# A change to a kernel

A Trainium2 kernel in raw Bass. Each change is traced through the code before it is run; then its result is given, and at the end why.

## The inputs

From the reference program:

~~~python
D_MODEL = 1024
BATCH = 1
SEQ = 2048
DEPTH = 1
DEC_BATCH = 8
DEC_SEQ = 4
PAST_LEN = 1024
PAGE_SIZE = 128
HEAD_DIM = 64
HEADS_PER_GROUP = 4
WINDOWS = (128, 512, 2048)
DILATIONS = (1, 4, 16)
N_HEADS = HEADS_PER_GROUP * len(WINDOWS)
ATTN_W = N_HEADS * HEAD_DIM
ATTN_OUT_W = HEADS_PER_GROUP * HEAD_DIM
BLOCK = 128
POOL_WINDOWS = (2, 4, 8, 16)
POOL_GROUPS = len(POOL_WINDOWS)
POOL_GW = 128
POOL_W = POOL_GROUPS * POOL_GW
POOL_STATE = max(POOL_WINDOWS) - 1
N_EXPERT_GROUPS = 4
EXPERTS_PER_GROUP = 8
N_EXPERTS = N_EXPERT_GROUPS * EXPERTS_PER_GROUP
TOP_K = 2
D_EXPERT = 512
MOE_BLOCK = 128
IN_W = 3 * ATTN_W + POOL_W + 2 * D_MODEL
NEG = -1e30
EPS = 1e-6
kernel_name = "hybrid_dilated_pool_hmoe_step"
_drawn_inputs = setup_inputs
def setup_inputs(seed: int = 0) -> dict:
    key = jax.random.key(seed)
    ks = iter(jax.random.split(key, 32))
    def nrm(shape, scale=1.0):
        return jax.random.normal(next(ks), shape, jnp.float32) * scale
    inp = {}
    inp['x_prompt'] = nrm((BATCH, SEQ, D_MODEL))
    inp['x_sample'] = nrm((DEC_BATCH, DEC_SEQ, D_MODEL))
    for w in WINDOWS:
        lb = min(w, PAST_LEN)
        inp['cache_k_w%d' % w] = nrm((DEC_BATCH, lb, HEADS_PER_GROUP, HEAD_DIM))
        inp['cache_v_w%d' % w] = nrm((DEC_BATCH, lb, HEADS_PER_GROUP, HEAD_DIM))
    inp['state_pool'] = nrm((DEC_BATCH, POOL_STATE, POOL_W))
    inp['ln1'] = 1.0 + nrm((D_MODEL,), 0.02)
    inp['w_in'] = nrm((D_MODEL, IN_W), D_MODEL ** -0.5)
    inp['q_gain'] = 1.0 + nrm((N_HEADS, HEAD_DIM), 0.02)
    inp['k_gain'] = 1.0 + nrm((N_HEADS, HEAD_DIM), 0.02)
    inp['pool_lin'] = nrm((POOL_GROUPS, POOL_GW, POOL_GW), POOL_GW ** -0.5)
    inp['pool_scale'] = 1.0 + nrm((POOL_W,), 0.02)
    inp['w_pa'] = nrm((ATTN_OUT_W, D_MODEL), ATTN_OUT_W ** -0.5)
    inp['w_pb'] = nrm((POOL_W, D_MODEL), POOL_W ** -0.5)
    inp['w_o'] = nrm((D_MODEL, D_MODEL), D_MODEL ** -0.5)
    inp['ln2'] = 1.0 + nrm((D_MODEL,), 0.02)
    inp['w_rg'] = nrm((D_MODEL, N_EXPERT_GROUPS), D_MODEL ** -0.5)
    inp['b_rg'] = nrm((N_EXPERT_GROUPS,), 0.01)
    inp['w_re'] = nrm((D_MODEL, N_EXPERTS), D_MODEL ** -0.5)
    inp['b_re'] = nrm((N_EXPERTS,), 0.01)
    inp['w_gate'] = nrm((N_EXPERTS, D_MODEL, D_EXPERT), D_MODEL ** -0.5)
    inp['w_up'] = nrm((N_EXPERTS, D_MODEL, D_EXPERT), D_MODEL ** -0.5)
    inp['w_down'] = nrm((N_EXPERTS, D_EXPERT, D_MODEL), D_EXPERT ** -0.5)
    return inp
def setup_inputs(seed=0):
    import zlib
    import numpy as np
    out = dict(_drawn_inputs(seed))
    spreads = {}
    factors = {'q_gain': 6.253,
     'k_gain': 2.842,
     'pool_scale': 3.072,
     'b_rg': 17.379,
     'ln2': 3.197,
     'b_re': 8.0}
    for name, (base, spread) in spreads.items():
        noise = np.random.default_rng([zlib.crc32(name.encode()), seed]).standard_normal(out[name].shape)
        drawn = base * np.exp(spread * noise) if base else spread * noise
        out[name] = __import__('jax').numpy.asarray(drawn.astype(out[name].dtype))
    for name, factor in factors.items():
        out[name] = (out[name] * factor).astype(out[name].dtype)
    return out
~~~

## The kernel

This version passes the check below. Parts that the changes do not touch are left out, as marked.

~~~python
from contextlib import ExitStack
import concourse.bass as bass
from concourse import mybir
F32 = mybir.dt.float32
F32R = mybir.dt.float32r
I32 = mybir.dt.int32
U32 = mybir.dt.uint32
ACT = mybir.ActivationFunctionType
ALU = mybir.AluOpType
AX = mybir.AxisListType
P = 128
D = 1024
# ... lines 13 to 15 left out
TILES = SEQ // P + 1
ROWS = TILES * P
HD, HG = 64, 4
GW = HG * HD
NG = 3
# ... lines 21 to 25 left out
PW = 512
PG = 4
# ... lines 28 to 37 left out
def by_twos(eng, n, body, peeled=1):
    for t in range(2 * peeled):
        body(t, t % 2, t // 2)
    if n // 2 > peeled:
        with eng.Fori(peeled, n // 2) as j:
            body(j * 2, 0, j)
            body(j * 2 + 1, 1, j)
    if n % 2:
        body(n - 1, 0, n // 2)
def rows(t):
    return bass.ds(t * P, P)
def wait_apart(eng, sem, count, done):
    if not isinstance(count, int) or count > 0:
        eng.wait_ge(*done)
        eng.wait_ge(sem, count)
class Memory:
    def __init__(self, nc, ctx, stage):
        self.nc, self.ctx, self.stage, self.sems = nc, ctx, stage, []
    def sb(self, name, shape, dt=F32):
        return self.ctx.enter_context(self.nc.sbuf_tensor(f"{self.stage}_{name}", shape, dt))
    def ps(self, name, shape, dt=F32):
        return self.ctx.enter_context(self.nc.psum_tensor(f"{self.stage}_{name}", shape, dt))
    def sem(self, name):
        self.sems.append(self.ctx.enter_context(self.nc.semaphore(f"{self.stage}_{name}")))
        return self.sems[-1]
    def pool_sem(self, name):
        self.sems.append(self.nc.alloc_semaphore(f"{self.stage}_{name}"))
        return self.sems[-1]
# ... lines 66 to 70 left out
def norm_and_turn(nc, x, ln1, ident_in, xT):
    with ExitStack() as ctx:
# ... lines 73 to 78 left out
        ident = m.sb("ident", [P, P])
# ... lines 80 to 83 left out
        turned = m.ps("turned", [P, 2, 2, 512])
# ... lines 85 to 92 left out
        hi_done = m.sem("hi_done")
        lo_done = m.sem("lo_done")
        stored = [m.pool_sem(f"stored{s}") for s in range(2)]
        block = m.block()
        @block.sync
        def _(sp):
            sp.dma_start(lnrow[:, :], ln1[None, :].partition_broadcast(P)).then_inc(consts_in, 16)
            sp.dma_start(ident[:, :], ident_in).then_inc(consts_in, 16)
            def load(t, s, k):
                if not (isinstance(t, int) and t < 2):
                    sp.wait_ge(normed, t - 1)
                sp.dma_start(xin[:, s, :], x[rows(t), :]).then_inc(x_in[s], 16)
            by_twos(sp, TILES, load)
        @block.gpsimd
        def _(pool):
            pool.memset(eps[:, :], EPS).then_inc(eps_set, 1)
            def store(t, s, k):
                pool.wait_ge(lo_done, t + 1)
# ... lines 111 to 115 left out
        def _(act):
            act.wait_ge(eps_set, 1)
            def root(t, s, k):
# ... lines 119 to 123 left out
                act.activation(rms[:, s:s + 1], ss[:, s:s + 1], ACT.Sqrt, bias=eps[:, 0:1],
                               scale=1.0 / D).then_inc(rooted, 1)
            def step(t, s, k):
# ... lines 127 to 131 left out
                act.activation(split[:, s, 0, :].rearrange("p (b n) -> p b n", b=2), turned[:, s, :, :],
                               ACT.Copy).then_inc(hi_done, 1)
# ... lines 134 to 136 left out
        def _(dve):
            dve.wait_ge(consts_in, 32)
            def norm(t, s):
# ... lines 140 to 144 left out
                dve.scalar_tensor_tensor(xn[:, s, :], xin[:, s, :], rstd[:, s:s + 1], lnrow[:, :],
                                         ALU.mult, ALU.mult).then_inc(normed, 1)
            def step(t, s, k):
                if not (isinstance(t, int) and t == TILES - 1):
                    norm(t + 1, 1 - s)
                dve.wait_ge(hi_done, t + 1)
                dve.tensor_tensor(split[:, s, 1, :].rearrange("p (b n) -> p b n", b=2), turned[:, s, :, :],
                                  split[:, s, 0, :].bitcast(F32).rearrange("p (b n) -> p b n", b=2),
                                  ALU.subtract).then_inc(lo_done, 1)
# ... lines 154 to 156 left out
        def _(pe):
            pe.wait_ge(consts_in, 32)
            def step(t, s, k):
                pe.wait_ge(normed, t + 1)
                if not (isinstance(t, int) and t < 2):
                    pe.wait_ge(lo_done, t - 1)
# ... lines 163 to 167 left out
def project(nc, xT, w_in, q_gain, k_gain, z, kept):
# ... lines 169 to 172 left out
    with ExitStack() as ctx:
# ... lines 174 to 188 left out
        w_loaded = [m.pool_sem(f"w_loaded{c}") for c in range(KC)]
# ... lines 190 to 193 left out
        products = m.sem("products")
# ... lines 195 to 201 left out
        stored = [m.pool_sem(f"stored{s}") for s in range(2)]
# ... lines 203 to 206 left out
        def _(sp):
            sp.dma_start(gain[:, 0, :], q_gain.rearrange("h d -> (h d)")[None, :].partition_broadcast(P)).then_inc(consts_in, 16)
            sp.dma_start(gain[:, 1, :], k_gain.rearrange("h d -> (h d)")[None, :].partition_broadcast(P)).then_inc(consts_in, 16)
            for g in range(len(groups)):
                def load(t, s, k, g=g):
                    before = g * TILES + t
                    if not (isinstance(t, int) and t < 2):
                        sp.wait_ge(products, before - 1)
                    elif g and t < 2:
                        sp.wait_ge(products, g * TILES)
                    sp.dma_start(xs[:, s, :, :, :].bitcast(F32), xT[t]).then_inc(x_loaded[s], 16)
                    if not (isinstance(t, int) and t == TILES - 1):
                        dst, src = kept[g]
                        sp.dma_start(dst[bass.ds(k, 1), s], src[bass.ds(k, 1), s]).then_inc(copied, 16)
# ... lines 221 to 223 left out
        def _(pool):
# ... lines 225 to 232 left out
            for g in range(len(groups)):
                if g + 1 < len(groups):
                    load_w(g + 1)
                def store(t, s, k, g=g):
                    pool.wait_ge(ready, g * TILES + t + 1)
                    pool.dma_start(z[groups[g][0]][rows(t), :], out[:, s, 0:width(g)]).then_inc(stored[s], 16)
# ... lines 239 to 245 left out
        def _(act):
            def split_w(g, c, wait):
                w = width(g)
                act.wait_ge(wait, 16 * (g + 1))
                act.activation(w_hi[g % 2][:, c, 0:w], w_raw[:, c, 0:w], ACT.Copy).then_inc(w_hi_done, 1)
# ... lines 251 to 253 left out
            for g, (name, _, nb) in enumerate(groups):
                def tile(t, s, k, g=g, name=name, nb=nb):
                    n = g * TILES + t
                    act.wait_ge(products, n + 1)
                    if name in "qk":
# ... lines 259 to 261 left out
                        act.activation(rms[:, :], ss[:, :], ACT.Sqrt, bias=eps[:, 0:1], scale=1.0 / HD).then_inc(rooted, 1)
                    else:
                        slot_free(act, g, t, s, k)
                        act.activation(out[:, s, 0:2 * nb].rearrange("p (b n) -> p b n", b=2), acc[:, s, :, 0:nb],
                                       ACT.Sigmoid if name in ("ga", "gb") else ACT.Copy).then_inc(ready, 1)
# ... lines 267 to 271 left out
        def _(dve):
            def split_w(g, c):
                w = width(g)
                dve.wait_ge(w_hi_done, KC * g + c + 1)
                dve.tensor_tensor(w_lo[g % 2][:, c, 0:w], w_raw[:, c, 0:w], w_hi[g % 2][:, c, 0:w].bitcast(F32),
                                  ALU.subtract).then_inc(w_lo_done, 1)
# ... lines 278 to 280 left out
            for g, (name, _, nb) in enumerate(groups):
                def tile(t, s, k, g=g, nb=nb):
# ... lines 283 to 295 left out
                    dve.tensor_tensor(out[:, s, 0:AW], out[:, s, 0:AW], gain[:, g, :], ALU.mult).then_inc(ready, 1)
# ... lines 297 to 302 left out
        def _(pe):
            for g, (name, _, nb) in enumerate(groups):
                hi, lo = w_hi[g % 2], w_lo[g % 2]
                pe.wait_ge(w_lo_done, KC * (g + 1))
                def tile(t, s, k, g=g, nb=nb, hi=hi, lo=lo):
# ... lines 308 to 318 left out
                    last.then_inc(products, 1)
                by_twos(pe, TILES, tile)
def wait(eng, sem, count):
    if not isinstance(count, int) or count > 0:
        eng.wait_ge(sem, count)
def by_fours(eng, n, body, peel_last=False):
    for s in range(4):
        body(s, s, 0)
    with eng.Fori(1, n // 4 - peel_last) as j:
        for s in range(4):
            body(j * 4 + s, s, j)
    if peel_last:
        for s in range(4):
            body(n - 4 + s, s, n // 4 - 1)
def prompt_attention(nc, z, att, ident_in, bias_in):
    NB = SEQ // P
    steps = NB * NG
    with ExitStack() as ctx:
        m = Memory(nc, ctx, "attn")
        ident = m.sb("ident", [P, P])
# ... lines 339 to 345 left out
        pr = m.sb("pr", [P, 2, HG, 2 * P])
# ... lines 347 to 349 left out
        ps_turn = m.ps("turn", [P, 2, 512])
# ... lines 351 to 368 left out
        stored = [m.pool_sem(f"stored{s}") for s in range(4)]
# ... lines 370 to 390 left out
        def _(sp):
            sp.dma_start(ident[:, :], ident_in).then_inc(consts_in, 16)
            sp.dma_start(bias[:, :, :, :], bias_in[0:NG + 1].rearrange("g p h k -> p g h k")).then_inc(consts_in, 16)
            sp.dma_start(bias1[:, :, :], bias_in[NG + 1]).then_inc(consts_in, 16)
            def load(g, n, s, j, i):
                r, own, former = place(g, i)
                wait(sp, qk_turned, n - 3)
                wait_apart(sp, weighted, n - 3, (consts_in, 48))
                qv, kv, vv = view("q", g), view("k", g), view("v", g)
                sp.dma_start(q[:, s, :], qv[r, bass.ds(own, P), :]).then_inc(qk_in[s], 16)
                sp.dma_start(k[:, s, 1, :], kv[r, bass.ds(own, P), :]).then_inc(qk_in[s], 16)
                sp.dma_start(v[:, s, 1, :], vv[r, bass.ds(own, P), :]).then_inc(v_in[s], 16)
                sp.dma_start(k[:, s, 0, :], kv[r, bass.ds(former, P), :]).then_inc(qk_in[s], 16)
                sp.dma_start(v[:, s, 0, :], vv[r, bass.ds(former, P), :]).then_inc(v_in[s], 16)
            all_blocks(sp, load)
# ... lines 406 to 416 left out
        def _(pe):
            def turn_qk(g, n, s, j):
# ... lines 419 to 421 left out
                for x, part in enumerate(parts):
                    last = pe.transpose(ps_turn[:, x // 3, (x % 3) * P:(x % 3 + 1) * P], part, ident[:, :])
                last.then_inc(qk_turned, 1)
            def scores(g, n, s):
                pe.wait_ge(qk_copied, n + 1)
                wait(pe, biased, n)
                for h in range(HG):
                    lo = HD * (h % 2)
                    for b in range(2 - nk(g), 2):
                        last = pe.matmul(ps_sc[:, SEAT[h], b * P:(b + 1) * P], qkT[lo:lo + HD, s % 2, h // 2, :],
                                         qkT[lo:lo + HD, s % 2, 2 + 2 * b + h // 2, :], start=True, stop=True)
                last.then_inc(scored, 1)
            def turn_p(g, n, s):
# ... lines 435 to 437 left out
                for h in range(HG):
                    for b in range(2 - nk(g), 2):
                        last = pe.transpose(ps_prT[:, SEAT[h], b, :], pr[:, s % 2, SEAT[h], b * P:(b + 1) * P], ident[:, :])
# ... lines 441 to 453 left out
            def step(g, n, s, j, i):
# ... lines 455 to 459 left out
                scores(g, n, s)
# ... lines 461 to 466 left out
            for n in (steps - 2, steps - 1):
                turn_p(NG - 1, n, n % 4)
                weigh_v(NG - 1, n, n % 4, n // 4)
        @block.vector
        def _(dve):
# ... lines 472 to 480 left out
            def step(g, n, s, j, i):
# ... lines 482 to 486 left out
                if g == 0 and isinstance(i, int) and i == 0:
                    table = bias[:, NG, :, :]
# ... lines 489 to 492 left out
                dve.scalar_tensor_tensor(sc[:, s % 2, :, b * P:2 * P], ps_sc[:, :, b * P:2 * P], HD ** -0.5,
                                         table, ALU.mult, ALU.add).then_inc(biased, 1)
# ... lines 495 to 499 left out
                dve.tensor_scalar(nmax[:, s, :], out[:, s, :, HD], -1.0, None, ALU.mult).then_inc(negated, 1)
# ... lines 501 to 503 left out
            for n in (steps - 2, steps - 1):
                copy_p(NG - 1, n, n % 4)
                copy_o(n, n % 4)
        @block.scalar
        def _(act):
            def copy_p(g, n, s):
# ... lines 510 to 512 left out
                act.activation(prT[:, s % 2, 0:2, b:2, :], ps_prT[:, 0:2, b:2, :], ACT.Copy).then_inc(p_copied_act, 1)
            def copy_qk(n, s):
                act.wait_ge(qk_turned, n + 1)
                wait(act, scored, n - 1)
                act.activation(qkT[:, s % 2, :, :].rearrange("p (a x) n -> p a (x n)", a=2), ps_turn[:, :, 0:3 * P],
                               ACT.Copy).then_inc(qk_copied, 1)
            copy_qk(0, 0)
            def step(g, n, s, j, i):
# ... lines 521 to 527 left out
                for h in range(HG):
                    act.activation(pr[:, s % 2, SEAT[h], b * P:2 * P], sc[:, s % 2, SEAT[h], b * P:2 * P], ACT.Exp,
                                   bias=nmax[:, s, h:h + 1], accum_out=out[:, s, h, HD + 1:HD + 2]).then_inc(exped, 1)
            all_blocks(act, step)
            for n in (steps - 2, steps - 1):
                copy_p(NG - 1, n, n % 4)
def sample_and_pooling(nc, z, att, caches_kv, joined, sbias_in, state, pool_lin, pool_scale, ident_in, inv_count_in, poolT):
# ... lines 535 to 538 left out
    with ExitStack() as ctx:
        m = Memory(nc, ctx, "mean")
        q = m.sb("q", [P, NG, HD])
        keys = m.sb("keys", [P, P + 1, HD])
        values = m.sb("values", [P, P + 1, HD])
        prod = m.sb("prod", [P, (P + 1) * HD])
        sbias = m.sb("sbias", [P, NG, P + 1])
# ... lines 546 to 548 left out
        att_out = m.sb("att_out", [P, NG, HD + 2])
# ... lines 550 to 552 left out
        k_in = m.sem("k_in")
        v_in = m.sem("v_in")
        k_read = m.sem("k_read")
        steps = m.sem("steps")
        negated = m.sem("negated")
        exped = m.sem("exped")
        v_read = m.sem("v_read")
# ... lines 560 to 567 stand in the diff
        esums = m.sb("esums", [P, 2, DEC_B, EXT])
        zT = m.sb("zT", [P, PG, ROWS])
        head = m.sb("head", [P, PG, PAD])
        inv = m.sb("inv", [P, PG, PAD])
        lin = m.sb("lin", [P, PG, P])
        scale = m.sb("scale", [P, PG])
        res_hi = m.sb("res_hi", [P, 2, 512], F32R)
        res_lo = m.sb("res_lo", [P, 2, 512], F32R)
        ps_turn = m.ps("turn", [P, 2, PG, P])
        ps_lin = m.ps("lin_ps", [P, 2, 512])
# ... lines 578 to 584 stand in the diff
        mixed = m.sem("mixed")
        mapped = m.sem("mapped")
        hi_done = m.sem("hi_done")
        lo_done = m.sem("lo_done")
        hi_stored = [m.sem(f"hi_stored{s}") for s in range(2)]
        lo_stored = [m.pool_sem(f"lo_stored{s}") for s in range(2)]
        block = m.block()
        chunks = [(c, min(c + 512, ROWS)) for c in range(0, ROWS, 512)]
        jobs = [(g, a, b) for g in range(PG) for a, b in chunks]
# ... lines 594 to 596 left out
            return DEC_B + (HG if g else 0)
        seen = {g: 16 * sum(n_dmas(x) for x in ORDER[:o + 1]) for o, g in enumerate(ORDER)}
        @block.sync
        def _(sp):
            sp.dma_start(ident[:, :], ident_in).then_inc(consts_in, 16)
            sp.dma_start(inv[:, :, :], inv_count_in).then_inc(consts_in, 16)
            sp.dma_start(lin[:, :, :], pool_lin.rearrange("g c d -> c g d")).then_inc(consts_in, 16)
# ... lines 604 to 609 stand in the diff
            for g in range(NG):
                for h in range(HG):
                    sp.dma_start(q[h::HG, g, :], new_rows("q", g)[h]).then_inc(q_in, 16)
            for o, g in enumerate(ORDER):
                n = LB[g] // DIL[g]
                if g == 0:
                    sp.wait_ge(joined_sem, 64)
                for i, (name, to, sem, used) in enumerate((("k", keys, k_in, k_read), ("v", values, v_in, v_read))):
                    wait(sp, used, o)
                    for b in range(DEC_B):
                        src = joined[i][b] if g == 0 else caches_kv[g][i][b]
                        rows_ = n + 1 if g == 0 else n
                        win = bass.AP(src.tensor, src.offset, [[HD, DEC_S * HG], [DIL[g] * GW, rows_], [1, HD]])
                        sp.dma_start(to[b * 16:(b + 1) * 16, 0:rows_, :], win).then_inc(sem, 16)
                    if g > 0:
                        for h in range(HG):
                            sp.dma_start(to[h::HG, n, :], new_rows(name, g)[h]).then_inc(sem, 16)
            for n, (g, a, b) in enumerate(jobs):
                sp.wait_ge(hi_done, n + 1)
                sp.dma_start(poolT[a // P:b // P, :, 0, g, :].rearrange("t p n -> p t n"),
                             res_hi[:, n % 2, 0:b - a].bitcast(F32).rearrange("p (t n) -> p t n", n=P)).then_inc(hi_stored[n % 2], 16)
            for o, g in enumerate(ORDER):
                sp.wait_ge(attended, o + 1)
                flat = att[g].rearrange("r (h e) -> (r h) e", e=HD + 2)
                for c in range(HG):
                    lo = SEQ * HG + c * P
                    sp.dma_start(flat[lo:lo + P, :], att_out[:, g, :]).then_inc(att_stored, 16)
            sp.wait_ge(att_stored, 16 * NG * HG)
            for s in range(2):
                sp.wait_ge(hi_stored[s], 16 * len(jobs) // 2)
        @block.gpsimd
# ... lines 641 to 650 stand in the diff
                               res_lo[:, n % 2, 0:b - a].bitcast(F32).rearrange("p (t n) -> p t n", n=P)).then_inc(lo_stored[n % 2], 16)
            for s in range(2):
                pool.wait_ge(lo_stored[s], 16 * len(jobs) // 2)
# ... lines 654 to 666 stand in the diff
            for g in range(PG):
                last = pe.transpose(ps_turn[:, 1, g, 0:rows_], st[0:rows_, g * P:(g + 1) * P], ident[0:rows_, 0:rows_])
            last.then_inc(turned, 1)
            for n, (g, a, b) in enumerate(jobs):
                pe.wait_ge(mixed, g + 1)
                wait(pe, lo_done, n - 1)
                pe.matmul(ps_lin[:, n % 2, 0:b - a], lin[:, g, :], zT[:, g, a:b], start=True, stop=True).then_inc(mapped, 1)
        @block.scalar
        def _(act):
            def exponentials(o):
                n = LB[ORDER[o]] // DIL[ORDER[o]] + 1
                act.wait_ge(negated, o + 1)
                act.activation(ex[:, 0:n], sc[:, 0:n], ACT.Exp, bias=nmax[:, 0:1],
                               accum_out=att_out[:, ORDER[o], HD + 1:HD + 2]).then_inc(exped, 1)
            def copy(t, s, k):
                act.wait_ge(turned, t + 1)
                act.activation(uT[:, :, bass.ds(t * P + PAD, P)], ps_turn[:, s, :, :], ACT.Copy).then_inc(copied, 1)
# ... lines 684 to 687 left out
            copy(SEQ // P - 1, 1, 0)
            act.wait_ge(turned, TILES)
            for g in range(PG):
                last = act.activation(ext[:, g, :, PSTATE:EXT], ps_turn[:, 0, g, 0:NS].rearrange("p (b s) -> p b s", b=DEC_B), ACT.Copy)
            last.then_inc(copied, 1)
            act.wait_ge(turned, TILES + 1)
            for g in range(PG):
# ... lines 695 to 717 stand in the diff
                dve.scalar_tensor_tensor(sc[:, 0:n], sc[:, 0:n], HD ** -0.5, sbias[:, g, 0:n], ALU.mult, ALU.add).then_inc(steps, 1)
                dve.wait_ge(steps, 3 * o + 2)
# ... lines 720 to 734 stand in the diff
                n_own += 1
                ins.then_inc(own, 1)
# ... lines 737 to 743 stand in the diff
                for level in range(g + 1):
                    d = 1 << level
                    dst, edst = sums[:, level % 2, :], esums[:, level % 2, :, :]
                    lo = 2 * d - 1
                    own_step(dve.tensor_tensor(dst[:, lo:W], src[:, lo:W], src[:, lo - d:W - d], ALU.add))
                    own_step(dve.tensor_tensor(edst[:, :, lo:EXT], esrc[:, :, lo:EXT], esrc[:, :, lo - d:EXT - d], ALU.add))
                    dve.wait_ge(own, n_own)
                    src, esrc = dst, edst
                w = 2 << g
                own_step(dve.tensor_tensor(head[:, g, :], src[:, PAD:2 * PAD], inv[:, g, :], ALU.mult))
                own_step(dve.scalar_tensor_tensor(zT[:, g, 0:SEQ], src[:, PAD:W], 1.0 / w, uT[:, g, PAD:W], ALU.mult, ALU.subtract))
                own_step(dve.scalar_tensor_tensor(zT[:, g, SEQ:SEQ + NS].rearrange("p (b s) -> p b s", b=DEC_B), esrc[:, :, PSTATE:EXT], 1.0 / w,
# ... lines 756 to 769 stand in the diff
        m = Memory(nc, ctx, "merge")
        KA, KP = GW // P, PW // P
        KW = KA + KP + KC
        w_raw = m.sb("w_raw", [P, 2, D])
        w_hi = m.sb("w_hi", [P, KW, D], F32R)
        w_lo = m.sb("w_lo", [P, KW, D], F32R)
        w_r = m.sb("w_r", [P, KC, NL])
        bias_r = m.sb("bias_r", [P, NL])
        lnrow = m.sb("lnrow", [P, D])
        ident = m.sb("ident", [P, P])
        eps = m.sb("eps", [P, 1])
        a_in = m.sb("a_in", [P, 2, NG, HG, HD + 2])
        p_in = m.sb("p_in", [P, 2, 2, PG, P], F32R)
# ... lines 783 to 785 left out
        wt = m.sb("wt", [P, NG, HG])
# ... lines 787 to 798 left out
        ps_turn = m.ps("turn", [P, 2, 512])
# ... lines 800 to 836 left out
        h_stored = [m.pool_sem(f"h_stored{s}") for s in range(2)]
        n_stored = m.pool_sem("n_stored")
        l_stored = m.pool_sem("l_stored")
# ... lines 840 to 844 left out
        def _(sp):
            for dst, src in ((ident[:, :], ident_in), (lnrow[:, :], ln2[None, :].partition_broadcast(P)),
# ... lines 847 to 851 left out
            for i, (w, c) in enumerate(w_rows):
                wait(sp, w_lo_done, i - 1)
                sp.dma_start(w_raw[:, i % 2, :], w[c * P:(c + 1) * P, :]).then_inc(w_in_sem[i % 2], 16)
            def load(t, s, k):
                wait_apart(sp, a_mixed, t - 1, (consts_in, 96))
                sp.dma_start(a_in[:, s].rearrange("p g h e -> p g (h e)"), att[:, rows(t), :].rearrange("g p e -> p g e")).then_inc(a_loaded[s], 16)
                wait_apart(sp, p_product, t - 1, (consts_in, 96))
                sp.dma_start(p_in[:, s].bitcast(F32), poolT[t]).then_inc(p_loaded[s], 16)
                wait_apart(sp, mixed, t, (consts_in, 96))
                sp.dma_start(gates[:, 0, :], z["ga"][rows(t), :]).then_inc(g_loaded, 16)
                sp.dma_start(gates[:, 1, :], z["gb"][rows(t), :]).then_inc(g_loaded, 16)
                wait_apart(sp, normed, t - 1, (consts_in, 96))
                if not (isinstance(t, int) and t < 2):
                    wait_apart(sp, h_stored[s], 16 * k, (consts_in, 96))
                sp.dma_start(xh[:, s, :], x[rows(t), :]).then_inc(x_loaded[s], 16)
            by_twos(sp, TILES, load)
        @block.gpsimd
        def _(pool):
            pool.memset(eps[:, :], EPS).then_inc(eps_set, 1)
            def store(t, s, k):
                wait_apart(pool, h_done, t + 1, (eps_set, 1))
                pool.dma_start(h_out[rows(t), :], xh[:, s, :]).then_inc(h_stored[s], 16)
                wait_apart(pool, normed, t + 1, (eps_set, 1))
                pool.dma_start(xn_out[rows(t), :], xn[:, :]).then_inc(n_stored, 16)
                wait_apart(pool, l_done, t + 1, (eps_set, 1))
                pool.dma_start(logits_out[rows(t), :], logits[:, s, :]).then_inc(l_stored, 16)
            by_twos(pool, TILES, store)
# ... lines 879 to 883 left out
        def _(pe):
            def product(ps, lhs, c0, chunks, n):
                for c in chunks:
                    for i, (part, w) in enumerate(((0, w_hi), (0, w_lo), (1, w_hi))):
# ... lines 888 to 891 left out
            def turn(src, n, done):
                for c in range(n):
                    last = pe.transpose(ps_turn[:, c // 4, (c % 4) * P:(c % 4 + 1) * P], src[:, c * P:(c + 1) * P], ident[:, :])
                last.then_inc(done, 1)
# ... lines 896 to 899 left out
            def step(t, s, k):
                if there(t - 1):
                    pe.wait_ge(mixed, t)
                    wait(pe, l_done, t - 2)
                    turn(mix, KC, m_turned)
                if there(t):
# ... lines 906 to 910 left out
                    turn(a_mix, KA, a_turned)
# ... lines 912 to 919 left out
                if there(t - 2):
                    pe.wait_ge(normed, t - 1)
                    turn(xn, KC, n_turned)
                if there(t - 1):
                    o_part(range(KC // 2, KC)).then_inc(o_product, 1)
                if there(t - 2):
                    pe.wait_ge(n_copied, t - 1)
                    for c in range(KC):
                        last = pe.matmul(ps_turn[:, 0, 0:NL], xnT[:, c, :], w_r[:, c, :], start=(c == 0), stop=(c == KC - 1))
# ... lines 929 to 933 left out
        def _(act):
            act.wait_ge(eps_set, 1)
            for i in range(KW):
                act.wait_ge(w_in_sem[i % 2], 16 * (i // 2 + 1))
                act.activation(w_hi[:, i, :], w_raw[:, i % 2, :], ACT.Copy).then_inc(w_hi_done, 1)
            def norm(t, s):
# ... lines 940 to 943 left out
                act.activation(rms[:, :], ss[:, :], ACT.Sqrt, bias=eps[:, 0:1], scale=1.0 / D).then_inc(rooted, 1)
            def weigh(t):
                act.wait_ge(lowered, t + 1)
                act.activation(wt[:, :, :], wt[:, :, :], ACT.Exp).then_inc(weights, 1)
            weigh(0)
            def step(t, s, k):
                if there(t - 1):
                    act.wait_ge(m_turned, t)
                    wait(act, o_product, t - 1)
                    act.activation(mT[:, 0, :, :].rearrange("p (b c) n -> p b (c n)", b=2), ps_turn[:, :, :], ACT.Copy).then_inc(m_hi, 1)
                if there(t):
                    act.wait_ge(a_turned, t + 1)
                    wait(act, a_product, t)
                    act.activation(aT[:, 0, :, :].rearrange("p c n -> p (c n)"), ps_turn[:, 0, 0:GW], ACT.Copy).then_inc(a_hi, 1)
                if there(t) and there(t + 1):
                    weigh(t + 1)
                if there(t - 2):
                    act.wait_ge(n_turned, t - 1)
                    wait(act, l_product, t - 2)
                    act.activation(xnT[:, :, :].rearrange("p (b c) n -> p b (c n)", b=2), ps_turn[:, :, :], ACT.Copy).then_inc(n_copied, 1)
# ... lines 964 to 969 left out
        def _(dve):
            dve.wait_ge(consts_in, 96)
            for i in range(KW):
                dve.wait_ge(w_hi_done, i + 1)
                dve.tensor_tensor(w_lo[:, i, :], w_raw[:, i % 2, :], w_hi[:, i, :].bitcast(F32), ALU.subtract).then_inc(w_lo_done, 1)
            def combine(t, s, k):
# ... lines 976 to 980 left out
                dve.tensor_tensor(wt[:, :, :], a[:, :, :, HD], mx[:, None, :].broadcast_to([P, NG, HG]), ALU.subtract).then_inc(lowered, 1)
                dve.wait_ge(weights, t + 1)
                dve.tensor_tensor(a[:, :, :, HD + 1], a[:, :, :, HD + 1], wt[:, :, :], ALU.mult).then_inc(own, 1)
# ... lines 984 to 988 left out
                dve.tensor_tensor(wt[:, :, :], wt[:, :, :], den[:, None, :].broadcast_to([P, NG, HG]), ALU.mult).then_inc(own, 1)
# ... lines 990 to 997 left out
            def split_a(t):
                dve.wait_ge(a_hi, t + 1)
                dve.tensor_tensor(aT[:, 1, :, :].rearrange("p c n -> p (c n)"), ps_turn[:, 0, 0:GW],
                                  aT[:, 0, :, :].bitcast(F32).rearrange("p c n -> p (c n)"), ALU.subtract).then_inc(a_split, 1)
# ... lines 1002 to 1004 left out
            def step(t, s, k):
                if there(t - 1):
                    dve.wait_ge(m_hi, t)
                    dve.tensor_tensor(mT[:, 1, :, :].rearrange("p (b c) n -> p b (c n)", b=2), ps_turn[:, :, :],
                                      mT[:, 0, :, :].bitcast(F32).rearrange("p (b c) n -> p b (c n)", b=2), ALU.subtract).then_inc(m_split, 1)
                if there(t):
                    dve.wait_ge(g_loaded, 32 * (t + 1))
                    dve.wait_ge(p_product, t + 1)
                    dve.tensor_tensor(halves(gates[:, 1, :]), halves(gates[:, 1, :]), ps_p[:, :, :], ALU.mult).then_inc(gated, 1)
# ... lines 1014 to 1016 left out
                if there(t):
                    dve.wait_ge(a_product, t + 1)
                    dve.tensor_tensor(halves(gates[:, 0, :]), halves(gates[:, 0, :]), ps_a[:, :, :], ALU.mult).then_inc(gated, 1)
# ... lines 1020 to 1026 left out
                if there(t - 2):
                    dve.wait_ge(l_product, t - 1)
                    wait(dve, l_stored, 16 * (t - 3))
                    dve.tensor_tensor(logits[:, s, :], ps_turn[:, 0, 0:NL], bias_r[:, :], ALU.add).then_inc(l_done, 1)
                if there(t - 1):
# ... lines 1032 to 1036 left out
                    dve.scalar_tensor_tensor(xn[:, :], xh[:, 1 - s, :], rstd[:, 0:1], lnrow[:, :], ALU.mult, ALU.mult).then_inc(normed, 1)
# ... lines 1038 to 1040 left out
def routing(nc, logits_in, a, slots, weight_out, counts_out, over_out, pairs):
    PADT, PADE = 16, 16
    with ExitStack() as ctx:
# ... lines 1044 to 1046 left out
        before = m.sb("before", [P, P])
# ... lines 1048 to 1080 left out
        cleared = m.sem("cleared")
# ... lines 1082 to 1088 left out
        zeroed = m.pool_sem("zeroed")
        scattered = m.pool_sem("scattered")
# ... lines 1091 to 1104 left out
        def _(pool):
            pool.memset(zero[:, :], 0).then_inc(cleared, 1)
            pool.memset(counts[:, :, 0:PADT, :], 0.0)
            pool.memset(second[:, :, 0:PADE], 0.0)
            pool.memset(ends[:, :, 0:PADE], 0.0).then_inc(cleared, 1)
            pool.wait_ge(cleared, 2)
# ... lines 1111 to 1140 left out
        def _(dve):
# ... lines 1142 to 1157 left out
            dve.wait_ge(cleared, 2)
            gl = lg[:, :, 0:EG]
            then(dve.tensor_reduce(t1[0][:, :], gl, AX.X, ALU.max))
            dve.tensor_tensor(g4[1][:, :, :], gl, over(t1[0][:, :], EG), ALU.subtract).then_inc(lowered, 1)
# ... lines 1162 to 1172 left out
            dve.tensor_tensor(t1[5][:, :], t1[3][:, :], t1[2][:, :], ALU.subtract).then_inc(lowered, 1)
# ... lines 1174 to 1229 left out
def experts(nc, xn, slots, counts_in, w_gate, w_up, w_down, ident_in, y_tok):
    U = 12
    with ExitStack() as ctx:
        m = Memory(nc, ctx, "moe")
        ident = m.sb("ident", [P, P])
# ... lines 1235 to 1244 left out
        ps_turn = m.ps("turn", [P, 2, 512])
# ... lines 1246 to 1255 left out
        class Kind:
            def __init__(self, f, number):
# ... lines 1258 to 1264 left out
                self.x_in = m.pool_sem(f"x_in_{f}")
# ... lines 1266 to 1276 left out
                self.stored = m.pool_sem(f"stored_{f}")
# ... lines 1278 to 1304 left out
        def _(sp):
            sp.dma_start(ident[:, :], ident_in).then_inc(consts_in, 16)
            sp.dma_start(counts[:, :], counts_in).then_inc(consts_in, 16)
            sp.dma_start(lists[:, :, :], slots[0:2 * NE * P, :].rearrange("(b p) w -> p b w", p=P)).then_inc(lists_in, 16)
            def load(e, s, k):
                for i in range(2):
                    wait(sp, w_lo, U * e - U + 6 + 2 * i)
                    for b, w in enumerate((w_gate, w_up)):
                        src = w[bass.ds(e, 1), i * 512:(i + 1) * 512, :].rearrange("o (c p) n -> p (o c) n", p=P)
                        sp.dma_start(raw_gu[:, 4 * i:4 * i + 4, b, :], src).then_inc(raw_in[i], 16)
                for i in range(2):
                    wait(sp, w_lo, U * e - U + 10 + 2 * i)
                    src = w_down[bass.ds(e, 1), i * 256:(i + 1) * 256, :].rearrange("o (c p) n -> p (o c) n", p=P)
                    sp.dma_start(raw_d[:, 2 * i:2 * i + 2, :], src).then_inc(raw_in[2 + i], 16)
# ... lines 1319 to 1438 left out
        def _(act):
            def split_hi(e, i):
# ... lines 1441 to 1443 left out
                act.activation(hi, raw, ACT.Copy).then_inc(w_hi, 1)
            def x_hi(B, e):
                act.wait_ge(B.x_turned, e + 1)
                wait(act, B.used, U * (e - 1) + 8)
                act.activation(B.xT[:, 0].rearrange("p (b c) n -> p b (c n)", b=2), ps_turn[:, :, :], ACT.Copy).then_inc(B.x_hi, 1)
# ... lines 1449 to 1452 left out
            def h_hi(B, e, half):
                act.wait_ge(B.h_turned, 2 * e + half + 1)
                wait(act, B.used, U * e)
                act.activation(B.hT[:, 0, 2 * half:2 * half + 2, :].rearrange("p c n -> p (c n)"), ps_h[:, half, 0:2 * P],
                               ACT.Copy).then_inc(B.h_hi, 1)
# ... lines 1458 to 1565 left out
def expert_overflow(nc, xn, slots, over_in, w_gate, w_up, w_down, ident_in, y_tok):
    with ExitStack() as ctx:
        m = Memory(nc, ctx, "over")
        ident = m.sb("ident", [P, P])
# ... lines 1570 to 1579 left out
        ps_turn = m.ps("turn", [P, 2, 512])
# ... lines 1581 to 1609 left out
        def _(sp):
            sp.dma_start(ident[:, :], ident_in).then_inc(consts_in, 16)
            sp.dma_start(over[:, :], over_in).then_inc(consts_in, 16)
            def load(j):
                e = sp.value_load(over[0:1, bass.ds(j + 1, 1)], min_val=0, max_val=NE - 1)
                wait_apart(sp, fresh, j + 1, (consts_in, 32))
                for dst, w in ((wg, w_gate), (wu, w_up), (wd, w_down)):
                    sp.dma_start(dst[:, :, :], w[bass.ds(e, 1)].rearrange("o (c p) n -> p (o c) n", p=P)).then_inc(w_in_sem, 16)
# ... lines 1618 to 1755 left out
def build(nc, a, outs):
# ... lines 1757 to 1762 left out
    poolT = dram("poolT", [TILES, P, 2, PG, P])
# ... lines 1764 to 1848 left out
~~~

## The check

Each version is built for the chip and then run in the instruction-level simulator with its race detector on. The run must end, and the outputs must be finite and agree with the reference within bounds. A version can fail by a data race, a semaphore race, a deadlock, NaN or inf, wrong values, a read of memory that it has not written, or a refusal by the build. The simulator fills memory that was never written with NaN and refuses most reads of bytes that still belong to an earlier tile.

## Change 1, to the kernel above

~~~diff
--- before.py
+++ after.py
@@ -560,8 +560,8 @@
         attended = m.sem("attended")
         att_stored = m.sem("att_stored")
         ident = m.sb("ident", [P, P])
-        u = m.sb("u", [P, 2, PW])
-        st = m.sb("st", [P, PW])
+        u = m.sb("u", [P, 4, PW])
+        st = prod[:, 0:PW]
         uT = m.sb("uT", [P, PG, W])
         ext = m.sb("ext", [P, PG, DEC_B, EXT])
         sums = m.sb("sums", [P, 2, W])
@@ -578,7 +578,7 @@
         consts_in = m.sem("consts_in")
         state_in = m.sem("state_in")
         cleared = m.sem("cleared")
-        u_in = [m.pool_sem(f"u_in{s}") for s in range(2)]
+        u_in = [m.sem(f"u_in{s}") for s in range(4)]
         turned = m.sem("turned")
         copied = m.sem("copied")
         own = m.sem("own")
@@ -604,6 +604,11 @@
             sp.dma_start(scale[:, :], pool_scale.rearrange("(g d) -> d g", d=P), allow_slow_non_contiguous=True).then_inc(consts_in, 16)
             sp.dma_start(st[0:DEC_B * PSTATE, :], state.rearrange("b t c -> (b t) c")).then_inc(state_in, 16)
             sp.dma_start(sbias[:, :, :], sbias_in).then_inc(sbias_sem, 16)
+            def load(t, s, j):
+                wait(sp, turned, t - 3)
+                sp.dma_start(u[:, s, :], z["u"][rows(t), :]).then_inc(u_in[s], 16)
+            by_fours(sp, TILES - 1, load)
+            load(TILES - 1, 0, 0)
             for i, name in enumerate("kv"):
                 sp.dma_start(joined[i][:, 0:P, :], caches_kv[0][i]).then_inc(joined_sem, 16)
                 sp.dma_start(joined[i][:, P:P + DEC_S, :], z[name][SEQ:SEQ + NS, 0:GW].rearrange("(b s) c -> b s c", b=DEC_B)).then_inc(joined_sem, 16)
@@ -641,10 +646,6 @@
         def _(pool):
             pool.memset(uT[:, :, 0:PAD], 0.0)
             pool.memset(zT[:, :, SEQ:ROWS], 0.0).then_inc(cleared, 1)
-            def load(t, s, k):
-                wait_apart(pool, turned, t - 1, (cleared, 1))
-                pool.dma_start(u[:, s, :], z["u"][rows(t), :]).then_inc(u_in[s], 16)
-            by_twos(pool, TILES, load)
             for n, (g, a, b) in enumerate(jobs):
                 pool.wait_ge(lo_done, n + 1)
                 pool.dma_start(poolT[a // P:b // P, :, 1, g, :].rearrange("t p n -> p t n"),
@@ -654,13 +655,14 @@
         @block.tensor
         def _(pe):
             pe.wait_ge(consts_in, 64)
-            def turn(t, s, k):
-                pe.wait_ge(u_in[s], 16 * k + 16)
+            def turn(t, s, j):
+                pe.wait_ge(u_in[s], 16 * j + 16)
                 wait(pe, copied, t - 1)
                 for g in range(PG):
-                    last = pe.transpose(ps_turn[:, s, g, :], u[:, s, g * P:(g + 1) * P], ident[:, :])
+                    last = pe.transpose(ps_turn[:, s % 2, g, :], u[:, s, g * P:(g + 1) * P], ident[:, :])
                 last.then_inc(turned, 1)
-            by_twos(pe, TILES, turn)
+            by_fours(pe, TILES - 1, turn)
+            turn(TILES - 1, 0, (TILES - 1) // 4)
             pe.wait_ge(state_in, 16)
             pe.wait_ge(copied, TILES)
             rows_ = DEC_B * PSTATE
@@ -695,23 +697,46 @@
                 last = act.activation(ext[:, g, :, 0:PSTATE], ps_turn[:, 1, g, 0:DEC_B * PSTATE].rearrange("p (b t) -> p b t", b=DEC_B), ACT.Copy)
             last.then_inc(copied, 1)
             act.wait_ge(consts_in, 64)
-            exponentials(0)
-            exponentials(1)
-            for n, (g, a, b) in enumerate(jobs):
-                act.wait_ge(mapped, n + 1)
-                if n >= 2:
-                    act.wait_ge(hi_stored[n % 2], 16 * (n // 2))
-                    act.wait_ge(lo_done, n - 1)
-                act.activation(res_hi[:, n % 2, 0:b - a], ps_lin[:, n % 2, 0:b - a], ACT.Copy, scale=scale[:, g:g + 1]).then_inc(hi_done, 1)
-            exponentials(2)
+            n_jobs = 0
+            def next_hi():
+                nonlocal n_jobs
+                for n in range(n_jobs, min(n_jobs + 2, len(jobs))):
+                    g, a, b = jobs[n]
+                    act.wait_ge(mapped, n + 1)
+                    if n >= 2:
+                        act.wait_ge(hi_stored[n % 2], 16 * (n // 2))
+                        act.wait_ge(lo_done, n - 1)
+                    act.activation(res_hi[:, n % 2, 0:b - a], ps_lin[:, n % 2, 0:b - a], ACT.Copy, scale=scale[:, g:g + 1]).then_inc(hi_done, 1)
+                n_jobs = min(n_jobs + 2, len(jobs))
+            next_hi()
+            for o in range(NG):
+                next_hi()
+                exponentials(o)
+                next_hi()
+                next_hi()
+                next_hi()
         @block.vector
         def _(dve):
-            def attend(o):
+            n_jobs = 0
+            def next_lo():
+                nonlocal n_jobs
+                for n in range(n_jobs, min(n_jobs + 2, len(jobs))):
+                    g, a, b = jobs[n]
+                    dve.wait_ge(hi_done, n + 1)
+                    if n >= 2:
+                        dve.wait_ge(lo_stored[n % 2], 16 * (n // 2))
+                    dve.scalar_tensor_tensor(res_lo[:, n % 2, 0:b - a], ps_lin[:, n % 2, 0:b - a], scale[:, g:g + 1],
+                                             res_hi[:, n % 2, 0:b - a].bitcast(F32), ALU.mult, ALU.subtract).then_inc(lo_done, 1)
+                n_jobs = min(n_jobs + 2, len(jobs))
+            def products(o):
                 g = ORDER[o]
                 n = LB[g] // DIL[g] + 1
-                pr = prod[:, 0:n * HD].rearrange("p (k d) -> p k d", d=HD)
+                return g, n, prod[:, 0:n * HD].rearrange("p (k d) -> p k d", d=HD)
+            def scores(o):
+                g, n, pr = products(o)
                 dve.wait_ge(k_in, seen[g])
                 dve.tensor_tensor(pr, keys[:, 0:n, :], q[:, g, :][:, None, :].broadcast_to([P, n, HD]), ALU.mult).then_inc(k_read, 1)
+                next_lo()
                 dve.wait_ge(k_read, o + 1)
                 dve.tensor_reduce(sc[:, 0:n], pr, AX.X, ALU.add).then_inc(steps, 1)
                 dve.wait_ge(steps, 3 * o + 1)
@@ -720,15 +745,18 @@
                 dve.tensor_reduce(att_out[:, g, HD:HD + 1], sc[:, 0:n], AX.X, ALU.max).then_inc(steps, 1)
                 dve.wait_ge(steps, 3 * o + 3)
                 dve.tensor_scalar(nmax[:, :], att_out[:, g, HD:HD + 1], -1.0, None, ALU.mult).then_inc(negated, 1)
+            def weigh(o):
+                g, n, pr = products(o)
                 dve.wait_ge(v_in, seen[g])
                 dve.wait_ge(exped, o + 1)
                 dve.tensor_tensor(pr, values[:, 0:n, :], ex[:, 0:n, None].broadcast_to([P, n, HD]), ALU.mult).then_inc(v_read, 1)
+                next_lo()
                 dve.wait_ge(v_read, o + 1)
                 dve.tensor_reduce(att_out[:, g, 0:HD], pr.rearrange("p k d -> p d k"), AX.X, ALU.add).then_inc(attended, 1)
+                next_lo()
                 dve.wait_ge(attended, o + 1)
             dve.wait_ge(sbias_sem, 16)
             dve.wait_ge(q_in, 16 * HG * NG)
-            attend(0)
             n_own = 0
             def own_step(ins):
                 nonlocal n_own
@@ -737,7 +765,7 @@
             dve.wait_ge(consts_in, 64)
             dve.wait_ge(cleared, 1)
             dve.wait_ge(copied, TILES + 1)
-            for g in range(PG):
+            def means(g):
                 if g:
                     dve.wait_ge(own, n_own)
                 src, esrc = uT[:, g, :], ext[:, g, :, :]
@@ -756,14 +784,16 @@
                                                   ext[:, g, :, PSTATE:EXT], ALU.mult, ALU.subtract))
                 dve.wait_ge(own, n_own)
                 dve.tensor_tensor(zT[:, g, 0:PAD], head[:, g, :], uT[:, g, PAD:2 * PAD], ALU.subtract).then_inc(mixed, 1)
-            attend(1)
-            for n, (g, a, b) in enumerate(jobs):
-                dve.wait_ge(hi_done, n + 1)
-                if n >= 2:
-                    dve.wait_ge(lo_stored[n % 2], 16 * (n // 2))
-                dve.scalar_tensor_tensor(res_lo[:, n % 2, 0:b - a], ps_lin[:, n % 2, 0:b - a], scale[:, g:g + 1],
-                                         res_hi[:, n % 2, 0:b - a].bitcast(F32), ALU.mult, ALU.subtract).then_inc(lo_done, 1)
-            attend(2)
+            for g in range(PG - 1):
+                means(g)
+            scores(0)
+            means(PG - 1)
+            next_lo()
+            weigh(0)
+            for o in (1, 2):
+                scores(o)
+                next_lo()
+                weigh(o)
 def merge_and_route(nc, x, z, att, poolT, w_pa, w_pb, w_o, ln2, w_rg, b_rg, w_re, b_re, ident_in, h_out, xn_out, logits_out):
     NL = EG + NE
     with ExitStack() as ctx:
~~~

### Trace

1. Hunks in order.
 - `u` grows from [P,2,PW] to [P,4,PW]; `st` becomes an alias `prod[:, 0:PW]`.
 - `u_in` becomes four `m.sem` semaphores instead of two pool semaphores.
 - SP gains `load`, 17 loads of `z["u"]`, before the `joined` copies; the Pool loads go, with their `wait_apart(pool, turned, t - 1, ...)`.
 - PE `turn` uses slot `s` of four in `u` and bank `s % 2` of `ps_turn`.
 - ACT interleaves `next_hi` (pairs of jobs) with `exponentials(o)`.
 - DVE splits `attend` into `scores` and `weigh`, with `next_lo` between instructions, and turns the means loop into `means(g)`.

2. Space. `u` goes from 4096 to 8192 bytes per partition and `st` gives back 2048, so growth is 2048. The large printed tensors, taking PAD as 16: `keys`, `values`, `prod` 129*64*4 = 33024 each, 99072; `zT` 34816; `uT` 33024; `sums` 16512; `u` 8192; `res_hi` and `res_lo` 8192. That is 199808. The smaller ones (`lin` 2048, `ext` about 2432, `sbias` 1548, `esums` about 1216, score rows about 1032, `att_out` 792, `q` 768, `ident`, `head`, `inv` 1024 together) add about 10.9 KB, near 210.7 KB. The Trainium skill's SBUF page gives about 208 KiB usable, 212992 bytes. The estimate fits by about 2 KB; PAD and some declarations are left out, so the exact total cannot be formed.

3. New load ring. `by_fours(sp, 16, load)` runs t = 0..3, then j = 1..3, and then `load(16, 0, 0)`. At t = 4 `wait(sp, turned, 1)` means PE has finished slot 0's tile 0. A middle trip, t = 9, slot 1, waits turned >= 6, so tile 5 is read. At t = 16, turned >= 13 covers tile 12. PE at t = 16 waits `u_in[0]` >= 16*4+16 = 80: tiles 0, 4, 8, 12, 16 give 80. Each slot has at most one load in flight, so a count cannot be met by a different load's parts.

4. Can PE start while SP sits in that ring? PE waits `consts_in` 64, and its DMAs are issued earlier on SP. `turn` also waits `copied` >= t - 1, from ACT's copies. Neither needs SP to be past the ring, so it drains. `turned` for bank `s % 2` is t's parity, matching ACT's `ps_turn[:, s, :, :]`, and t = 16 lands in bank 0, which the `ext` copy reads.

5. Alias `st`. Does DVE's first write to `prod` overtake PE's read of the state? The load of `st` signals `state_in`; PE waits 16 before the transposes. ACT's last copy of those transposes raises `copied` to 18 (16 tile copies, one for the new rows, one for the state). DVE now passes `dve.wait_ge(copied, TILES + 1)` = 18 before `scores(0)`, the first writer of `prod`. The alias is ordered.

6. Job counts. `chunks` has 5 entries (0, 512, 1024, 1536, 2048), so `jobs` has 20, or 10 pairs. `next_hi` is called 1 + 3*4 = 13 times. `next_lo` is called once in `scores(0)`, once after `means(PG - 1)`, twice in `weigh(0)`, then 4 times for each of o = 1, 2: 12. All 20 jobs are covered on both, extra calls being empty.

7. Orders by hand, first trips. DVE: `means(0..2)`, then `scores(0)`: product into `prod`, `next_lo` for jobs 0, 1, then scores up to `negated` = 1. ACT: the first `next_hi` does jobs 0, 1 with no storage wait (n < 2), needing `mapped` 1 and 2; PE needs only `mixed` >= 1 and a count at most 0. So `hi_done` = 2, DVE finishes lo 0, 1 with `lo_done` = 2, and `negated` reaches 1. DVE goes on to `means(3)` and then `next_lo` for jobs 2, 3, which begins `dve.wait_ge(hi_done, 3)`.

8. ACT's next trip: inside `for o in range(NG)` the first thing is `next_hi()` for jobs 2, 3, ahead of `exponentials(0)`. For n = 2: `act.wait_ge(mapped, 3)`, satisfied since PE's `wait(pe, lo_done, 1)` passes; then `act.wait_ge(hi_stored[0], 16)`. Who increments `hi_stored[0]`? The SP loop `for n, (g, a, b) in enumerate(jobs): sp.wait_ge(hi_done, n + 1); sp.dma_start(poolT..., ).then_inc(hi_stored[n % 2], 16)`. No other printed line does.

9. Where is SP at that moment? That loop stands after `for o, g in enumerate(ORDER)`, which the diff does not alter. For o = 0 `wait(sp, used, 0)` is nothing. For o = 1 the keys wait `k_read` >= 1, met by the product in `scores(0)`; then the values wait `v_read` >= 1. For o = 2 it would need `k_read` >= 2 and `v_read` >= 2. SP executes its queue in order, so the hi stores cannot be issued before all those waits pass.

10. Who gives `v_read` = 1? The `values` product in `weigh(0)` on DVE. That stands after the `next_lo()` of step 7, stopped at `hi_done` >= 3. Even past it, `weigh(0)` waits `exped` >= 1, whose activation is behind ACT's jobs 2, 3. So: SP waits `v_read` 1 from DVE; DVE waits `hi_done` 3 from ACT; ACT waits `hi_stored[0]` 16 from SP's later stores. This is a closed ring of three with no schedule that opens it.

11. Did the earlier arrangement escape this? There ACT ran `exponentials(0)` and `exponentials(1)` before any job, and DVE ran `attend(0)`, the means and `attend(1)` before any lo job. So `v_read` reached 2 and SP left the ORDER loop before job 2 asked for `hi_stored`. The change moves jobs ahead of those and leaves the SP stores in place.

12. Could the lo stores matter first? They sit on Pool, whose queue is now free after the memsets: `pool.wait_ge(lo_done, 1)` and 2 are met, so `lo_stored` advances. Pool then stops at `lo_done` 3, also held by the ring.

13. Other memory. Between `scores(0)` and `weigh(0)` the reuse of `prod` sits behind `exped`, which follows the reductions via `negated`; `scores(1)` comes after `attended`. PE's reuse of a `ps_lin` bank waits `lo_done`, which is after the hi read. DVE and ACT on the same bank are ordered by `hi_done` and `lo_done`. These close.

14. Weighing: the space total looks tight yet sufficient, and the ring, alias and counts close. The certain fault is the three-way wait of step 10, met at job 2 before any attention output is finished. The forecast is a deadlock.

Verdict before the run: it deadlocks (chance of passing: 3 in 100).

### Result

The version deadlocked.

~~~text
DeadlockException: Deadlock detected!
simulate(): machine quiescent with 9 timeline(s) still parked — deadlock:
  Core 0: DVE waits for ACT, ACT waits for SP, SP waits for DVE.
  The program has branches, so an instruction said to be still to come may never run.
  Core 0: DVE is stuck at I-6493 (EventSemaphore, just before kernel.py:728): mean_hi_done (Sem187) is 2 and must be >= 3. ACT I-6343 (Activation, kernel.py:709) would add 1, but comes 1 instruction after I-6342, where ACT is stuck; 17 more instructions would add to it.
  Core 0: ACT is stuck at I-6342 (EventSemaphore, just before kernel.py:709): mean_hi_stored0 (Sem189) is 0 and must be >= 16. SP I-6043 (DMACopy, kernel.py:634) would add 16, but comes 32 instructions after I-6008, where SP is stuck; 9 more instructions would add to it.
  Core 0: SP is stuck at I-6008 (DMACopy, kernel.py:628): mean_v_read (Sem172) is 0 and must be >= 1. DVE I-6500 (TensorTensor, kernel.py:752) would add 1, but comes 5 instructions after I-6493, where DVE is stuck; 2 more instructions would add to it.
  Core 0: PE is stuck at I-6238 (Matmult, kernel.py:675): mean_lo_done (Sem188) is 2 and must be >= 3. DVE I-6494 (TensorScalarPtr, kernel.py:728) would add 1, but comes 1 instruction after I-6493, where DVE is stuck; 17 more instructions would add to it.
  Core 0: PL is stuck at I-6109 (DMACopy, kernel.py:651): mean_lo_done (Sem188) is 2 and must be >= 3. DVE I-6494 (TensorScalarPtr, kernel.py:728) would add 1, but comes 1 instruction after I-6493, where DVE is stuck; 17 more instructions would add to it.
~~~

## Trying a fix

Step 10 found it: DVE waits `hi_done` 3, ACT waits `mean_hi_stored0` 16, SP waits `v_read` 1 with the raising store 32 instructions later. The hi stores can go to a queue without attention waits. Pool already stores lo per job; its semaphores come from `pool_sem`.

~~~diff
--- before.py
+++ after.py
@@ -587,5 +587,5 @@
         hi_done = m.sem("hi_done")
         lo_done = m.sem("lo_done")
-        hi_stored = [m.sem(f"hi_stored{s}") for s in range(2)]
+        hi_stored = [m.pool_sem(f"hi_stored{s}") for s in range(2)]
         lo_stored = [m.pool_sem(f"lo_stored{s}") for s in range(2)]
         block = m.block()
@@ -630,8 +630,4 @@
                         for h in range(HG):
                             sp.dma_start(to[h::HG, n, :], new_rows(name, g)[h]).then_inc(sem, 16)
-            for n, (g, a, b) in enumerate(jobs):
-                sp.wait_ge(hi_done, n + 1)
-                sp.dma_start(poolT[a // P:b // P, :, 0, g, :].rearrange("t p n -> p t n"),
-                             res_hi[:, n % 2, 0:b - a].bitcast(F32).rearrange("p (t n) -> p t n", n=P)).then_inc(hi_stored[n % 2], 16)
             for o, g in enumerate(ORDER):
                 sp.wait_ge(attended, o + 1)
@@ -641,6 +637,4 @@
                     sp.dma_start(flat[lo:lo + P, :], att_out[:, g, :]).then_inc(att_stored, 16)
             sp.wait_ge(att_stored, 16 * NG * HG)
-            for s in range(2):
-                sp.wait_ge(hi_stored[s], 16 * len(jobs) // 2)
         @block.gpsimd
         def _(pool):
@@ -648,8 +642,12 @@
             pool.memset(zT[:, :, SEQ:ROWS], 0.0).then_inc(cleared, 1)
             for n, (g, a, b) in enumerate(jobs):
+                pool.wait_ge(hi_done, n + 1)
+                pool.dma_start(poolT[a // P:b // P, :, 0, g, :].rearrange("t p n -> p t n"),
+                               res_hi[:, n % 2, 0:b - a].bitcast(F32).rearrange("p (t n) -> p t n", n=P)).then_inc(hi_stored[n % 2], 16)
                 pool.wait_ge(lo_done, n + 1)
                 pool.dma_start(poolT[a // P:b // P, :, 1, g, :].rearrange("t p n -> p t n"),
                                res_lo[:, n % 2, 0:b - a].bitcast(F32).rearrange("p (t n) -> p t n", n=P)).then_inc(lo_stored[n % 2], 16)
             for s in range(2):
+                pool.wait_ge(hi_stored[s], 16 * len(jobs) // 2)
                 pool.wait_ge(lo_stored[s], 16 * len(jobs) // 2)
         @block.tensor
~~~

Pool's hi store of job n needs only `hi_done` n + 1 and earlier lo jobs, so job 2 gets its 16 and `exponentials(0)` follows. Later pairs keep one order on ACT and DVE, and each slot ends at 160. The two `pool_sem` semaphores replace the two that `u_in` gave up. The risk is a race or a semaphore limit that the deadlock hid; nothing printed points to one. Chance of passing: 90 in 100.

The patched version passed the check.

The run confirms that the ring is gone and that no race, limit or wrong value stood behind it; the patched version was not run on a chip. The patch cures the fault: Pool's queue holds no attention wait. Each hi store now follows the lo store of the job before, so hi and lo stores no longer come from separate queues. SP could also have kept them, interleaved with the `ORDER` loads; that was not run.

## Why change 1 failed

The rule, from the code and the message, is that a queue cannot pass an unmet wait, so an increment behind it never comes. The Trainium skill's DMA page places a DMA's wait on the issuing sequencer before dispatch. A chip would therefore hang likewise (not run). Before the change, `attend(0)` and `attend(1)` stood ahead of every lo job, so the counts that SP's attention waits need were reached first.

The trace in hindsight. Step 10 decided it, resting on steps 8 and 9. Step 12's Pool stop is confirmed too.

Step 11 says more than the code shows at "SP left the ORDER loop before job 2 asked for `hi_stored`". The old lines order `v_read` = 2 before job 2, through `mapped` 3, `lo_done` 1 and `attend(1)`. Nothing orders SP's remaining loads before that request; SP was merely free to finish them.

The other numbers recount correctly: 20 jobs, 13 and 12 calls, 80, 18, 199808 bytes. Step 2 rested on left-out declarations; since the program was built and the patched version passed, the space fits.

To carry over. When work is moved earlier between other steps, find which queue raises each semaphore it waits on, and check that no wait ahead of that increment depends on something now placed after the moved work.
